# A change to a kernel

A Trainium2 kernel in raw Bass. Each change is traced through the code before it is run; then its result is given, and at the end why.

## The inputs

From the reference program:

~~~python
D_MODEL = 1024
BATCH = 1
SEQ = 1024
DEPTH = 1
DEC_BATCH = 8
DEC_SEQ = 4
PAST_LEN = 4096
PAGE_SIZE = 128
MIX_WIDTH = D_MODEL
NSA_WIDTH = MIX_WIDTH // 2
POOL_WIDTH = MIX_WIDTH - NSA_WIDTH
HEAD_DIM = 64
N_HEADS = NSA_WIDTH // HEAD_DIM
N_KV_HEADS = 2
GROUP = N_HEADS // N_KV_HEADS
ROPE_DIM = HEAD_DIM // 4
ROPE_THETA = 500000.0
CMP_BLOCK = 32
CMP_STRIDE = 16
CMP_HIDDEN = 256
SLC_BLOCK = 64
TOPK_BLOCKS = 16
WINDOW = 512
Q_BLOCK = 128
POOL_WINDOWS = (2, 4, 8, 16)
POOL_GROUP_WIDTH = POOL_WIDTH // len(POOL_WINDOWS)
POOL_STATE = max(POOL_WINDOWS) - 1
D_FF = 2816
RMS_EPS = 1e-6
FORCE_SCORE = 1e4
NEG_INF = -1e30
ATTN_SCALE = HEAD_DIM ** -0.5
KV_WIDTH = 2 * N_KV_HEADS * HEAD_DIM
OFF_KV_CMP = NSA_WIDTH
OFF_KV_SLC = OFF_KV_CMP + KV_WIDTH
OFF_KV_WIN = OFF_KV_SLC + KV_WIDTH
OFF_GATE = OFF_KV_WIN + KV_WIDTH
OFF_POOL = OFF_GATE + 3 * N_HEADS
IN_WIDTH = OFF_POOL + POOL_WIDTH
kernel_name = 'nsa_pool_macaron_hybrid_step'
~~~

The reference program's inputs, by name, type and shape:

~~~text
x_prompt: float32 [1, 1024, 1024]
x_sample: float32 [8, 4, 1024]
cache_kv_cmp: float32 [1, 320, 128, 2, 2, 64]
cache_kv_slc: float32 [1, 320, 128, 2, 2, 64]
page_table: int32 [8, 32]
state_kv_win: float32 [1, 8, 512, 2, 2, 64]
state_pool: float32 [1, 8, 15, 512]
n_ffn1: float32 [1, 1024]
w_ffn1_gate: float32 [1, 1024, 2816]
w_ffn1_up: float32 [1, 1024, 2816]
w_ffn1_down: float32 [1, 2816, 1024]
n_mix: float32 [1, 1024]
w_in: float32 [1, 1024, 1816]
w_cmp_k1: float32 [1, 2048, 256]
w_cmp_k2: float32 [1, 256, 64]
pe_cmp_k: float32 [1, 32, 64]
w_cmp_v1: float32 [1, 2048, 256]
w_cmp_v2: float32 [1, 256, 64]
pe_cmp_v: float32 [1, 32, 64]
w_pool: float32 [1, 4, 128, 128]
pool_scale: float32 [1, 512]
w_out: float32 [1, 1024, 1024]
n_ffn2: float32 [1, 1024]
w_ffn2_gate: float32 [1, 1024, 2816]
w_ffn2_up: float32 [1, 1024, 2816]
w_ffn2_down: float32 [1, 2816, 1024]
n_final: float32 [1024]
~~~

## The kernel

This version passes the check below. Parts that the changes do not touch are left out, as marked.

~~~python
from contextlib import ExitStack
import numpy as np
import concourse.bass as bass
from concourse import mybir
F32 = mybir.dt.float32
F32R = mybir.dt.float32r
I32 = mybir.dt.int32
ACT = mybir.ActivationFunctionType
ALU = mybir.AluOpType
AX = mybir.AxisListType
P = 128
BANK = 512
D_MODEL, SEQ, DEC_BATCH, DEC_SEQ = 1024, 1024, 8, 4
LOWS_AHEAD = 3
PAST_LEN, PAGE, WINDOW = 4096, 128, 512
N_SAMPLE = DEC_BATCH * DEC_SEQ
T = SEQ + N_SAMPLE
CHUNKS = 3
CH = T // CHUNKS
KT = D_MODEL // P
TT = SEQ // P + 1
D_FF = 2816
FT = D_FF // P
HD, N_HEADS, N_KV, GROUP = 64, 8, 2, 4
NSA_WIDTH, POOL_WIDTH, KV_WIDTH = 512, 512, 256
OFF_CMP, OFF_SLC, OFF_WIN, OFF_GATE = 512, 768, 1024, 1280
OFF_POOL = OFF_GATE + 3 * N_HEADS
IN_WIDTH = OFF_POOL + POOL_WIDTH
CMP_STRIDE, CMP_HIDDEN, CMP_BLOCK = 16, 256, 32
SLC_BLOCK = 64
POOL_WINDOWS = (2, 4, 8, 16)
POOL_STATE = 15
# ... lines 33 to 37 left out
        self.sem, self.n = sem, 0
# ... lines 39 to 44 left out
class Mem:
    def __init__(self, nc):
        self.nc, self.serial, self.stage_sems, self.ended_sems = nc, 0, [], []
    def sem(self, name):
        self.stage_sems.append(self.lasting_sem(name))
        return self.stage_sems[-1]
    def lasting_sem(self, name):
        self.serial += 1
        return self.nc.alloc_semaphore(name=f"{name}_{self.serial}")
# ... lines 54 to 62 left out
    def sb(self, stack, name, shape, dt=F32, side=None):
        self.serial += 1
        return stack.enter_context(self.nc.sbuf_tensor(f"{name}_{self.serial}", shape, dt, side=side))
    def ps(self, stack, name, shape=(P, BANK)):
        self.serial += 1
        return stack.enter_context(self.nc.psum_tensor(f"{name}_{self.serial}", list(shape), F32))
def product3(pe, out, w_hi, w_lo, x_hi, x_lo, first, last, onto=False):
# ... lines 70 to 74 left out
class LateNorm:
    def __init__(self, mem, scope, late_scope, K, name, side=None, lasting=False, folded=(), bare=False):
        self.K, self.folded = K, folded
        self.gain = mem.sb(scope, name + "_gain", [P, KT], side=side)
# ... lines 79 to 81 left out
        sem = mem.lasting_sem if lasting else mem.sem
        self.gain_in = sem(name + "_gain_in")
# ... lines 84 to 93 left out
    def load(self, sp, gain):
        sp.dma_start(self.gain[:], gain).then_inc(self.gain_in, 16)
    def square(self, act, xT, c):
        for k in range(0, KT, KT // 2):
            if c:
# ... lines 99 to 107 stand in the diff
        act.wait_ge(self.var_done, c + 1)
        act.activation(self.inv[:, chunk(c)], self.var_of(c), ACT.Sqrt).then_inc(self.root_done, 1)
    def folds(self, c):
# ... lines 111 to 133 left out
    def low(self, dve, xT, h_hi, h_lo, c, ks=range(KT)):
        dve.wait_ge(self.gain_in, 16)
        for k in ks:
            dve.wait_ge(self.hi_done, KT * c + k + 1)
            dve.scalar_tensor_tensor(h_lo[:, k, chunk(c)], xT[:, k, chunk(c)], self.gain[:, k:k + 1],
                                     h_hi[:, k, chunk(c)].bitcast(F32), ALU.mult, ALU.subtract).then_inc(self.lo_done, 1)
# ... lines 140 to 155 left out
class FinishRows:
    def __init__(self, mem, scope, K, xT, gain_row, y_prompt, y_sample):
        self.K, self.xT, self.gain_row, self.targets = K, xT, gain_row, (y_prompt, y_sample)
        self.gain = mem.sb(scope, "fin_gain", [P, D_MODEL])
# ... lines 160 to 162 left out
        self.gain_in, self.turned = mem.sem("fin_gain_in"), mem.sem("fin_turned")
# ... lines 164 to 177 left out
    def load(self, sp):
        sp.dma_start(self.gain[:], self.gain_row.to_broadcast([P, D_MODEL])).then_inc(self.gain_in, 16)
    def store(self, sp, t):
# ... lines 181 to 184 left out
        target = self.targets[0][t * P:t * P + n, :] if t < TT - 1 else self.targets[1]
        sp.dma_start(target, self.y[t][0:n, :]).then_inc(self.out_sem[t], 16)
    def wait_stored(self, sp):
        for sem in self.out_sem:
# ... lines 189 to 223 left out
    def invert_and_left(self, dve, t):
# ... lines 225 to 236 left out
        width = BANK if self.shared(t) else D_MODEL
        dve.scalar_tensor_tensor(y[0:n, 0:width], self.banks[t][0:n, 0:width], inv, self.gain[0:n, 0:width],
                                 ALU.mult, ALU.mult).then_inc(self.left_done, 1)
class TokenNorm:
    def __init__(self, mem, scope, early_scope, name, K, sums, inv):
        self.K, self.sums, self.inv = K, sums, inv
# ... lines 243 to 281 left out
    def take(self, act, i):
        first, last = 4 * P * i, min(4 * P * (i + 1), T)
        act.wait_ge(self.spread_done, min(4 * (i + 1), TT))
        act.activation(self.inv[:, first:last], self.banks[i][:, 0:last - first], ACT.Copy).then_inc(self.taken, 1)
def stage_ffn(nc, mem, K, xT, gain, w_gate, w_up, w_down, name, b_sum, copies=(), copied=None,
              ahead=None, finish=None, prepared=None):
    PAIRS = FT // 2
    KH = KT // 2
# ... lines 290 to 292 left out
    PLAIN_FORMS = (0, 4, 6, 7)
    PLACE_OF = {0: (0, 0), 4: (KH, 0), 5: (KH, 1), 6: (0, 1), 1: (0, 2), 3: (KH, 2)}
    HIGH_ORDER, LOW_ORDER = (1, 2, 3, 6), (2, 1, 3, 6)
    SUM_OF = {1: (0, 1), 2: (1, 2), 3: (0, 3), 5: (1, 4)}
# ... lines 297 to 301 left out
    wd_v = w_down.rearrange("(f p) n -> p f n", p=P)
    def order_of(q):
# ... lines 304 to 311 stand in the diff
        inv = norm.inv
        if finish:
            with ExitStack() as fin_scope:
                gain_row, y_prompt, y_sample, others_stored = finish
                fin = FinishRows(mem, fin_scope, K, xT, gain_row, y_prompt, y_sample)
# ... lines 317 to 325 left out
        with ExitStack() as landing:
            last_sum = mem.sb(landing, name + "_last_sum", [P, KH, CH])
        last_lo = mem.sb(scope, name + "_last_lo", [P, KH, CH], F32R)
        last_hi = mem.sb(scope, name + "_last_hi", [P, KH, CH], F32R)
        with ExitStack() as after:
            next_sq = mem.sb(after, name + "_next_sq", [P, KT, CH])
# ... lines 332 to 340 stand in the diff
            wd_raw = flat_w[:, 0:2 * D_MODEL].rearrange("p (s n) -> p s n", s=2)
            spare_temp = flat_w[:, 2 * D_MODEL:2 * D_MODEL + CH]
            wd_lo = wd_lo[:, 0:2 * D_MODEL].rearrange("p (s n) -> p s n", s=2)
        else:
            with ExitStack() as landing:
                wd_raw = mem.sb(landing, name + "_wd_raw", [P, 2, D_MODEL])[:]
            wd_lo = mem.sb(scope, name + "_wd_lo", [P, 2, D_MODEL], F32R)[:]
        base, fifth, far, near = [mem.sb(scope, f"{name}_{part}", [P, CH])[:] for part in ("base", "fifth", "far", "near")]
        above = spare_temp if ahead else mem.sb(scope, name + "_above", [P, CH])[:]
        third = norm.var[:]
        norm.tmp = above
        doubles = [mem.ps(scope, f"{name}_bank{i}", (P, 2 * BANK)) for i in range(4)]
        singles = [x[:, i * BANK:(i + 1) * BANK] for x in doubles for i in range(2)]
        bank_1, bank_6, bank_5, bank_7, bank_gate, bank_up = [x[:, 0:CH] for x in singles[2:8]]
        down_bank = [x[:, 0:CH] for x in singles[0:4]]
# ... lines 356 to 363 stand in the diff
                                                mem.sem(name + "_b_hi_done"), mem.sem(name + "_b_lo_done"))
        s_hi_done, s_lo_done = mem.sem(name + "_s_hi_done"), mem.sem(name + "_s_lo_done")
# ... lines 366 to 412 left out
        with nc.Block() as block:
            @block.gpsimd
            def _(pool):
                if copies:
                    pool.wait_ge(raw_landed[1][1], 32)
                for target, source in copies:
                    pool.dma_start(target, source).then_inc(copied, 16)
                if finish:
                    pool.wait_ge(fin.gain_in, 16)
# ... lines 422 to 425 left out
            def _(sp):
                def load_half(v, j, k, split):
                    if v:
                        sp.wait_ge(w_lo_done, 8 * v - 16 + split if v > 2 else 4 * v - 3 + 2 * j + k // KH)
                    sp.dma_start(gu_raw[:, j, k:k + KH], (wg_v, wu_v)[j][:, k:k + KH, v, :]).then_inc(
                        raw_landed[j][k // KH], 16)
                def load_raw(v):
                    load_half(v, 0, 0, 4)
                    load_half(v, 0, KH, 6)
                    load_half(v, 1, 0, 7)
                    load_half(v, 1, KH, 8)
                def load_down(q):
# ... lines 438 to 446 stand in the diff
                    if q + 1 < PAIRS:
                        load_raw(2 * q + 2)
                if finish:
                    sp.wait_ge(product_done, event(FT, 0))
                    fin.load(sp)
# ... lines 452 to 456 left out
                if ahead:
# ... lines 458 to 460 left out
                    sp.dma_start(next_load[0], next_load[1]).then_inc(next_landed, 16)
                    sp.wait_ge(next_norm.gain_in, 16)
            @block.scalar
            def _(act):
                def high_w(v, i):
# ... lines 466 to 468 left out
                    else:
                        act.wait_ge(raw_landed[RAW_OF[i][0]][RAW_OF[i][1] // KH], 16 * v + 16)
                    if n >= 4:
                        act.wait_ge(product_done, form_used(n - 4))
                    act.activation(w_hi[:, n % 4], form(i), ACT.Copy).then_inc(w_hi_done, 1)
                def scale(i, c, k0):
                    whole = operand(i)[0]
                    act.wait_ge(norm.gain_in, 16)
# ... lines 477 to 480 left out
                def high_b(i, count):
                    act.wait_ge(b_made, count)
                    whole, high, _ = operand(i)
                    act.activation(high, whole, ACT.Copy).then_inc(b_hi_done, 1)
                def high_s(k0):
                    for k in range(k0, k0 + KH):
                        act.activation(s_hi[:, k], xT[:, k, chunk(2)], ACT.Copy,
                                       scale=norm.gain[:, k:k + 1]).then_inc(s_hi_done, 1)
# ... lines 489 to 491 left out
                def high_a(g, c):
                    act.wait_ge(act_done[c], g + 1)
# ... lines 494 to 503 stand in the diff
                    token_norm.diagonals(act)
                high_s(0)
                high_s(KH)
                if prepared:
                    norm.square(act, xT, 2)
# ... lines 509 to 603 left out
            def _(dve):
                def sum_w(v, i):
                    gate_1, gate_2, up_1, up_2 = gu_raw[:, 0, 0:KH], gu_raw[:, 0, KH:KT], gu_raw[:, 1, 0:KH], gu_raw[:, 1, KH:KT]
                    at, count = SUM_OF[i]
# ... lines 608 to 629 left out
                def low_b(i):
                    whole, high, low = operand(i)
                    dve.wait_ge(b_hi_done, HIGH_ORDER.index(i) + 1)
                    dve.wait_ge(b_made, READ_BY[i])
                    dve.tensor_tensor(low, whole, high.bitcast(F32), ALU.subtract).then_inc(b_lo_done, 1)
# ... lines 635 to 642 left out
                def activate(g, c, up, ready, count):
                    dve.wait_ge(silu_scaled[c], g + 1)
                    dve.wait_ge(ready, count)
                    dve.tensor_tensor(gate_of[c], gate_of[c], up, ALU.mult).then_inc(act_done[c], 1)
# ... lines 647 to 661 left out
                def down_low(q):
                    dve.wait_ge(wd_hi_done, q + 1)
                    dve.tensor_tensor(wd_lo, wd_raw, wd_hi[:].bitcast(F32), ALU.subtract).then_inc(wd_split, 1)
                def first_tile():
# ... lines 666 to 674 stand in the diff
                    low_s(0)
                    low_s(KH)
                    if prepared:
# ... lines 678 to 691 left out
                    if prepared:
                        norm.invert(dve, 2)
                    activate(0, 1, bank_7, product_done, event(0, 4))
                    plain_gate(0, 2, bank_gate, 5)
# ... lines 696 to 701 stand in the diff
                    low_w(1, 7)
                    low_a(0, 2)
                def second_tile():
                    if not prepared:
# ... lines 706 to 838 left out
            def _(pe):
# ... lines 840 to 844 left out
                def strassen(g, i, which, out, opens):
                    if g == 2 and which in LOW_ORDER:
                        pe.wait_ge(b_lo_done, LOW_ORDER.index(which) + 1)
                    _, high, low = operand(which)
# ... lines 849 to 861 left out
                def first_tile():
                    for c in range(CHUNKS):
                        for j, bank in enumerate(((bank_1, bank_5, bank_gate)[c], (bank_6, bank_7, bank_up)[c])):
                            for k in range(KT):
# ... lines 866 to 872 left out
                                high, low = ((s_hi[:, k, :], s_lo[:, k, :]) if c == 2 else
# ... lines 874 to 883 left out
                def second_tile():
                    for slot in range(4):
                        j, half = slot // 2, slot % 2
                        pe.wait_ge(w_lo_done, 4 + slot + 1)
                        for c in (1, 0, 2):
# ... lines 889 to 891 left out
                            for part in range(KH):
                                k = KH * half + part
                                high, low = ((s_hi[:, k, :], s_lo[:, k, :]) if c == 2 else
# ... lines 895 to 989 left out
def stage_compress_prompt(nc, mem, K, packed, w1_first, w1_second, w2, bias, kc_out, vc_out, constants, narrow,
# ... lines 991 to 995 left out
    UNITS = KT // 2
    with ExitStack() as scope:
# ... lines 998 to 1005 left out
        rows = [mem.sb(scope, f"cp_rows{j}", [P, CMP_HIDDEN]) for j in range(2)]
# ... lines 1007 to 1014 left out
        turned, x_hi_done, x_ready = mem.sem("cp_turned"), mem.sem("cp_x_hi_done"), mem.sem("cp_x_ready")
# ... lines 1016 to 1020 left out
        with nc.Block() as block:
# ... lines 1022 to 1085 left out
            def _(pe):
# ... lines 1087 to 1133 left out
                for q in range(UNITS):
                    turn(0, q)
                pe.wait_ge(zeroed, 1)
                hidden_of(0, after_first)
                hidden_of(1, after_second)
# ... lines 1139 to 1145 stand in the diff
    SLOTS = CMP_BLOCK // CMP_STRIDE
    NF = CMP_HIDDEN // P
    UNITS = 2 * KT
    RING, AHEAD, XRING = 3, 2, 4
    ROW = CMP_STRIDE * KV_WIDTH
    N_PAGES = PAST_LEN // PAGE
    DIFF_EVEN, DIFF_ODD, ODD = 0, 1, 2
    TOTAL = NS * UNITS
    LAST = (NS - 1) * UNITS
    GELU_AFTER, SECOND_AFTER = AHEAD + 1, AHEAD + 2
# ... lines 1156 to 1158 left out
    turn_list, place = [], {}
# ... lines 1160 to 1174 left out
        place[x] = i
        taken_by_dve.append((taken_by_dve[-1] if i else 0) + (x[0] != "x" or x[2] == 0))
    with ExitStack() as scope:
        raw = trunk[:].rearrange("p k t -> p (k t)")[:, 0:2 * ROW].rearrange("p (h n) -> p h n", h=2)
        with ExitStack() as x_scope:
            x_in = [mem.sb(x_scope, f"cs_x_in{i}", [P, D_MODEL]) for i in range(XRING)]
        page_int = mem.sb(scope, "cs_page_int", [N_PAGES, NS], I32)
        page_float = mem.sb(scope, "cs_page_float", [N_PAGES, NS])
# ... lines 1183 to 1189 stand in the diff
        w1_lo = [mem.sb(scope, f"cs_w1_lo{j}", [P, 3, KT, CMP_HIDDEN], F32R) for j in range(2)]
        w2_sb = mem.sb(scope, "cs_w2", [P, 2, NF, HD])
        pe_sb = mem.sb(scope, "cs_pe", [P, 2, SLOTS * KT])
        x = [mem.sb(scope, f"cs_x{i}", [P, 3, WIDTH + 2]) for i in range(RING)]
        x_hi = [mem.sb(scope, f"cs_x_hi{i}", [P, 3, WIDTH + 2], F32R) for i in range(RING)]
        x_lo = [mem.sb(scope, f"cs_x_lo{i}", [P, 3, WIDTH + 2], F32R) for i in range(RING)]
# ... lines 1196 to 1203 stand in the diff
        index_landed, pages_ready = mem.sem("cs_index_landed"), mem.sem("cs_pages_ready")
        rows_done, rows_ready = mem.sem("cs_rows_done"), mem.sem("cs_rows_ready")
        w_landed = [mem.sem(f"cs_w_landed{j}") for j in range(2)]
        pe_landed, w2_landed = mem.sem("cs_pe_landed"), mem.sem("cs_w2_landed")
        raw_landed = [[mem.sem(f"cs_raw_landed{i}{h}") for h in range(2)] for i in range(2)]
        x_landed = [mem.sem(f"cs_x_landed{i}") for i in range(XRING)]
# ... lines 1210 to 1212 left out
        packed_done, turned, turn_taken = mem.sem("cs_packed_done"), mem.sem("cs_turned"), mem.sem("cs_turn_taken")
        x_half_taken, x_squared = mem.sem("cs_x_half_taken"), mem.sem("cs_x_squared")
        odd_done, x_hi_done = mem.sem("cs_odd_done"), mem.sem("cs_x_hi_done")
        diff_lo_done, odd_lo_done = mem.sem("cs_diff_lo_done"), mem.sem("cs_odd_lo_done")
# ... lines 1217 to 1223 stand in the diff
            return tile[:, m, 0:WIDTH].rearrange("p (g n) -> p g n", g=N_KV)
        mem.begin_stage()
        with nc.Block() as block:
            @block.sync
            def _(sp):
                def load_x(t):
                    if t < XRING:
                        sp.wait_ge(turned, place[("c", LAST + KT - 1)] + 1)
                    else:
                        sp.wait_ge(turned, place[("x", t - XRING, 1)] + 1)
                        sp.wait_ge(x_squared, t - XRING + 1)
                    if t < TT - 1:
                        sp.dma_start(x_in[t % XRING][:], x_prompt[t * P:(t + 1) * P, :]).then_inc(x_landed[t % XRING], 16)
                    else:
# ... lines 1238 to 1245 stand in the diff
                for j in range(2):
                    if j == 1:
                        for target, rows in constants:
                            sp.dma_start(target, rows).then_inc(constants_landed, 16)
                        for i in range(2):
                            sp.dma_start(pe_sb[:, i], pe_cols[i]).then_inc(pe_landed, 16)
                        for h in range(2):
                            sp.wait_ge(raw_landed[0][h], 16)
# ... lines 1254 to 1257 left out
                for b in range(NS - 2):
                    save(b)
# ... lines 1260 to 1268 stand in the diff
                    pool.tensor_tensor(whole[j][:, ODD, k0:k1], whole[j][:, 0, k0:k1], whole[j][:, 1, k0:k1],
                                       ALU.add).then_inc(w_summed, 1)
# ... lines 1271 to 1275 left out
                def gather(b, h):
                    if b:
                        pool.wait_ge(packed_done, 4 * b - 1 + h)
                    pool.indirect_dma_start(raw[:, h], None, source,
                                            bass.IndirectOffsetOnAxis(ap=rows_of[:, h, b:b + 1], axis=0)
                                            ).then_inc(raw_landed[b % 2][h], 16)
# ... lines 1282 to 1296 left out
            def _(act):
                def high_w1(j, k0, k1):
                    for m in range(3):
                        last = act.activation(w1_hi[j][:, m, k0:k1], whole[j][:, m, k0:k1], ACT.Copy)
                    last.then_inc(w_hi_done, 1)
                def pack(b, j, h):
                    act.wait_ge(raw_landed[b % 2][h], 16 * (b // 2 + 1))
# ... lines 1304 to 1310 stand in the diff
                    else:
                        act.wait_ge(mm_done, n // KT * (KT - 1) + n % KT + 1)
                def take_odd(n):
                    i, s = place[("c", n)], n % RING
                    act.wait_ge(turned, i + 1)
                    if n >= RING:
                        act.wait_ge(odd_lo_done, n - RING + 1)
                    act.activation(chunks_of(x[s], ODD), both(turn_bank[i % 2])[:, 1], ACT.Copy).then_inc(odd_done, 1)
                def high_x(n):
                    i, s = place[("c", n)], n % RING
                    act.wait_ge(turn_taken, taken_by_dve[i])
                    if n >= RING:
                        read(n - RING)
                    act.activation(x_hi[s][:], x[s][:], ACT.Copy).then_inc(x_hi_done, 1)
                def take_shared(b, j):
                    for f in range(NF):
# ... lines 1327 to 1329 left out
                        act.activation(shared[:, f], sum_bank[f][ODD][:, 0:WIDTH].rearrange("p (g n) -> p g n", g=N_KV),
                                       ACT.Copy).then_inc(shared_done, 1)
                def take_x_half(t):
                    i = place[("x", t, 1)]
                    rows = P if t < TT - 1 else N_SAMPLE
                    act.wait_ge(turned, i + 1)
                    act.activation(trunk[:, 4:8, t * P:t * P + rows],
                                   turn_bank[i % 2][:].rearrange("p (k n) -> p k n", k=4)[:, :, 0:rows],
                                   ACT.Copy).then_inc(x_half_taken, 1)
                def square_x(t):
                    rows = P if t < TT - 1 else N_SAMPLE
                    act.wait_ge(x_landed[t % XRING], 16 * (t // XRING + 1))
# ... lines 1342 to 1381 left out
            def _(dve):
# ... lines 1383 to 1387 left out
                def low_w1(j, k0, k1):
                    for m in range(3):
                        last = dve.tensor_tensor(w1_lo[j][:, m, k0:k1], whole[j][:, m, k0:k1],
                                                 w1_hi[j][:, m, k0:k1].bitcast(F32), ALU.subtract)
                    last.then_inc(w_split, 1)
                def take_chunks(n):
# ... lines 1394 to 1406 left out
                    dve.tensor_tensor(chunks_of(x[s], DIFF_ODD)[:, :, 0:PAIRS - 1], even[:, :, 1:PAIRS],
                                      odd[:, :, 0:PAIRS - 1], ALU.subtract).then_inc(turn_taken, 1)
# ... lines 1409 to 1413 left out
                def take_x(t):
                    i = place[("x", t, 0)]
                    rows = P if t < TT - 1 else N_SAMPLE
                    dve.wait_ge(turned, i + 1)
                    dve.tensor_copy(trunk[:, 0:4, t * P:t * P + rows],
                                    turn_bank[i % 2][:].rearrange("p (k n) -> p k n", k=4)[:, :, 0:rows]
                                    ).then_inc(turn_taken, 1)
                def add(b, j):
                    if 2 * b + j > 0:
                        dve.wait_ge(turned, place[("o", *divmod(2 * b + j - 1, 2))] + 1)
                    for f in range(NF):
# ... lines 1425 to 1432 left out
                        for m in (DIFF_EVEN, DIFF_ODD):
                            dve.wait_ge(sum_done, 3 * (NF * (2 * b + j) + f) + m + 2)
                            dve.tensor_tensor(hidden[:, f].rearrange("p g (n e) -> p e g n", e=2)[:, m],
                                              sum_bank[f][m][:, 0:WIDTH].rearrange("p (g n) -> p g n", g=N_KV),
                                              shared[:, f], ALU.add).then_inc(added, 1)
                def take_out(b, j):
                    i = place[("o", b, j)]
                    dve.wait_ge(turned, i + 1)
# ... lines 1441 to 1447 stand in the diff
                for h in range(2):
                    last = dve.tensor_scalar(rows_of[:, h], sum_bank[0][0][:, 0:NS], chunk_sb[:, h:h + 1], None, ALU.add)
                last.then_inc(rows_ready, 1)
                dve.wait_ge(constants_landed, 16 * len(constants))
                dve.tensor_scalar(pages[:], pages[:], 0, page_limit, ALU.max, ALU.min)
# ... lines 1453 to 1475 left out
            def _(pe):
                def room(i):
                    if i >= 2:
# ... lines 1479 to 1481 left out
                        else:
                            pe.wait_ge(turn_taken, taken_by_dve[i - 2])
                    return turn_bank[i % 2]
                def turn_chunks(n):
                    b, u = divmod(n, UNITS)
                    j, k = divmod(u, KT)
                    bank = room(place[("c", n)])
# ... lines 1489 to 1495 stand in the diff
                    tr.then_inc(turned, 1)
                def turn_x(t, half):
                    bank = room(place[("x", t, half)])
                    n = P if t < TT - 1 else N_SAMPLE
                    if half == 0:
                        pe.wait_ge(x_landed[t % XRING], 16 * (t // XRING + 1))
# ... lines 1502 to 1505 left out
                    tr.then_inc(turned, 1)
                def multiply(n):
                    b, u = divmod(n, UNITS)
                    j, k = divmod(u, KT)
                    s, first, last = n % RING, k == 0, k == KT - 1
# ... lines 1511 to 1515 left out
                    for f in range(NF):
                        for i, m in enumerate((ODD, DIFF_EVEN, DIFF_ODD)):
# ... lines 1518 to 1523 left out
                            width = WIDTH + 2 if b == 0 and m != ODD else WIDTH
# ... lines 1525 to 1561 left out
def stage_project(nc, mem, K, trunk, gain, w_in, z, z_sample, uT, outs, constants, state_pool, w_pool,
# ... lines 1563 to 1567 left out
    for first in range(0, OFF_POOL, QUARTER):
# ... lines 1569 to 1579 left out
    UNITS = [(i, m, c) for i in range(2) for m in range(2) for c in range(CHUNKS)]
    U = len(UNITS)
    UNITS += [(i, t, None) for i in range(2, len(GROUPS)) for t in range(TT)]
    at = {u: n for n, u in enumerate(UNITS)}
# ... lines 1584 to 1588 left out
    NS = DEC_BATCH * POOL_STATE
    maps_behind = {(2, 5): 0, (2, 8): 1, (3, 2): 2, (3, 6): 3}
    with ExitStack() as scope:
        norm.sq, norm.tmp = z[:, 0:KT, OFF_CMP:OFF_CMP + CH], z[:, 1, 864:864 + CH]
# ... lines 1593 to 1610 left out
        w_used, ahead, cmp_stored = mem.sem("in_w_used"), mem.sem("in_ahead"), mem.sem("in_cmp_stored")
# ... lines 1612 to 1617 left out
        landed, turned, rows_taken = mem.sem("pl_landed"), mem.sem("pl_turned"), mem.sem("pl_rows_taken")
# ... lines 1619 to 1627 left out
        with nc.Block() as block:
            @block.sync
            def _(sp):
                def load(i):
                    if i:
                        sp.wait_ge(w_split, KT * i)
                    at_column = 0
                    for start, n in GROUPS[i]:
                        sp.dma_start(w_raw[:, :, at_column:at_column + n],
                                     w_view[:, :, start:start + n]).then_inc(w_landed, 16)
                        at_column += n
# ... lines 1639 to 1657 left out
            def _(pool):
# ... lines 1659 to 1671 left out
                for n, (key, off) in enumerate((("cmp", OFF_CMP), ("slc", OFF_SLC), ("win", OFF_WIN))):
                    pool.wait_ge(rotated, n + 1)
                    pool.wait_ge(z_taken, TAKEN[group_with(off + KV_WIDTH - 1)])
                    first = 0 if key != "win" else (SEQ - WINDOW) // P
# ... lines 1676 to 1685 left out
            def _(act):
                def high(i):
                    n = WIDTHS[i]
                    if i == 0:
                        act.wait_ge(first_landed, 16)
                    else:
                        act.wait_ge(w_landed, LANDED[i])
                    for k in range(KT):
                        if i and k < KT - 1:
                            act.wait_ge(w_used, (KT - 1) * (i - 1) + k + 1)
                        elif i:
                            act.wait_ge(done, last_of[i - 1] + 1)
                        act.activation(w_hi[:, k, 0:n], w_raw[:, k, 0:n], ACT.Copy).then_inc(w_hi_done, 1)
# ... lines 1699 to 1740 left out
                def low(i):
                    n = WIDTHS[i]
                    for k in range(KT):
                        dve.wait_ge(w_hi_done, KT * i + k + 1)
                        dve.tensor_tensor(w_lo[:, k, 0:n], w_raw[:, k, 0:n], w_hi[:, k, 0:n].bitcast(F32),
                                          ALU.subtract).then_inc(w_split, 1)
# ... lines 1747 to 1923 left out
def stage_attend_prompt(nc, mem, K, z, kcp, vcp, mixT, saved_rows, loads_ahead, ahead, rows_out, copied,
# ... lines 1925 to 1934 left out
    RING = 2
# ... lines 1936 to 1960 left out
    at = {x: i for i, x in enumerate(order)}
# ... lines 1962 to 1993 left out
        turn_bank = [mem.ps(scope, f"at_turn_bank{i}") for i in range(2)]
        out_bank = [mem.ps(scope, f"at_out_bank{i}") for i in range(2)]
        kc_step, kc_ready = mem.sem("at_kc_step"), mem.sem("at_kc_ready")
        rows_saved, spread_landed = mem.sem("at_rows_saved"), mem.sem("at_spread_landed")
        dup_ready, turned, hi_done, split = (mem.sem("at_dup_ready"), mem.sem("at_turned"),
                                             mem.sem("at_hi_done"), mem.sem("at_split"))
# ... lines 2000 to 2073 left out
                def high(x):
                    i = at[x]
                    bank = turn_bank[i % 2]
                    act.wait_ge(turned, i + 1)
                    if x[0] == "k":
                        _, _, b, half = x
                        act.activation(kT_hi[:, b, half * BANK:(half + 1) * BANK], bank[:], ACT.Copy).then_inc(hi_done, 1)
                    elif x[0] == "q":
                        act.activation(q_split[:, x[1] % 2], bank[:].rearrange("p (r n) -> p r n", r=GROUP),
                                       ACT.Copy, scale=SCALE).then_inc(hi_done, 1)
                    elif x[0] == "v":
                        v, rows = products[x], rows_of(x)
                        if v >= RING:
                            act.wait_ge(pv_done, v - RING + 1)
                        act.activation(turned_hi[v % RING][0:rows, :], bank[0:rows, :], ACT.Copy).then_inc(hi_done, 1)
                    else:
                        if x[1]:
                            act.wait_ge(rows_saved, 16 * x[1])
                        act.activation(factor_rows[:], bank[0:ROWS, 0:P], ACT.Copy).then_inc(hi_done, 1)
# ... lines 2093 to 2138 left out
                def low(x):
                    i = at[x]
                    bank = turn_bank[i % 2]
                    dve.wait_ge(hi_done, i + 1)
                    if x[0] == "k":
                        _, _, b, half = x
                        out = (slice(None), b, slice(half * BANK, (half + 1) * BANK))
                        dve.tensor_tensor(kT_lo[out], bank[:], kT_hi[out].bitcast(F32), ALU.subtract).then_inc(split, 1)
                    elif x[0] == "q":
                        low_half = q_split[HD:2 * HD, x[1] % 2]
                        dve.scalar_tensor_tensor(
                            low_half, bank[HD:2 * HD, :].rearrange("p (r n) -> p r n", r=GROUP), SCALE,
                            low_half.bitcast(F32), ALU.mult, ALU.subtract).then_inc(split, 1)
                    elif x[0] == "v":
                        v, rows = products[x], rows_of(x)
                        dve.tensor_tensor(turned_lo[v % RING][0:rows, :], bank[0:rows, :],
                                          turned_hi[v % RING][0:rows, :].bitcast(F32), ALU.subtract).then_inc(split, 1)
                        if x in behind:
                            scale(*behind[x])
                    else:
                        dve.engine_nop().then_inc(split, 1)
# ... lines 2160 to 2347 left out
def stage_attend_sample(nc, mem, K, z_s, pages, cache_slc, state_win, kc, vc, gate, win_mask, ahead,
                        ahead_count, mixT, w_out, w_out_raw, w_out_landed, state_ahead, state_ahead_landed, vc_landed,
                        mask_landed):
    NP = PAST_LEN // PAGE
    HB = 2
    RQ = DEC_BATCH // HB
# ... lines 2354 to 2357 left out
    GP = BANK // P
    KG = NP // GP
    RING = 4
# ... lines 2361 to 2365 left out
    STEPS = ([("w", 0, None)] + [("p", 0, g) for g in range(5)] + [("w", 1, None)]
# ... lines 2367 to 2373 left out
    UNITS = [2 if kind == "w" else 1 for kind, _, _ in STEPS]
# ... lines 2375 to 2407 left out
        out_rows = [mem.sb(scope, f"as_out_rows{h}", [P, P]) for h in range(HB)]
# ... lines 2409 to 2819 left out
def stage_out_project(nc, mem, K, trunk, x_saved, w_out, w_raw_all, w_landed, mix_hi, mix_lo, norm, gain,
# ... lines 2821 to 2825 left out
    with ExitStack() as scope:
# ... lines 2827 to 2830 left out
        norm.sq = spare[:, 0:KT * CH].rearrange("p (k n) -> p k n", k=KT)
        norm.tmp = spare[:, KT * CH:(KT + 1) * CH]
# ... lines 2833 to 2839 left out
        with nc.Block() as block:
# ... lines 2841 to 2861 left out
            def _(act):
                def high(m):
                    act.wait_ge(w_landed[m % AHEAD], 16 * (m // AHEAD + 1))
                    act.activation(w_hi[m][:], w_raw[m % AHEAD], ACT.Copy).then_inc(w_hi_done, 1)
# ... lines 2866 to 2887 left out
            def _(dve):
                def low(m):
                    dve.wait_ge(w_hi_done, m + 1)
                    dve.tensor_tensor(w_lo[m][:], w_raw[m % AHEAD], w_hi[m][:].bitcast(F32),
                                      ALU.subtract).then_inc(w_split, 1)
# ... lines 2893 to 2955 left out
def stage_copy(nc, mem, pairs):
    copied = mem.sem("copied")
    with nc.Block() as block:
        @block.sync
        def _(sp):
            for target, source in pairs:
                sp.dma_start(target, source).then_inc(copied, 16)
            sp.wait_ge(copied, 16 * len(pairs))
def trunk_step(nc, x_prompt, x_sample, cache_cmp, cache_slc, page_table, state_win, state_pool,
# ... lines 2965 to 2971 left out
    kc_saved = nc.dram_tensor("kc_saved", [P, DEC_BATCH, PAST_LEN // CMP_STRIDE], F32).ap()
    vc_saved = nc.dram_tensor("vc_saved", [P, DEC_BATCH, 2, P], F32).ap()
# ... lines 2974 to 2980 left out
    with ExitStack() as whole:
        mem = Mem(nc)
        K = {"ident": mem.sb(whole, "ident", [P, P]), "ones": mem.sb(whole, "ones", [P, P])}
        pages = mem.sb(whole, "pages", [1, DEC_BATCH * n_pages], I32)
# ... lines 2985 to 2995 stand in the diff
                         state_win[0, b].rearrange("t c g d -> t (c g d)")[DEC_SEQ:WINDOW, :]) for b in range(DEC_BATCH)]
        state_copies.append((new_pool_sample[0, :, 0:POOL_STATE - DEC_SEQ, :], state_pool[0, :, DEC_SEQ:POOL_STATE, :]))
        states_copied = mem.lasting_sem("states_copied")
        projection = whole.enter_context(ExitStack())
        h_hi = mem.sb(projection, "in_h_hi", [P, KT, T], F32R, side="right")
        with ExitStack() as landing:
            f1_b_sum = mem.sb(landing, "f1_b_sum", [P, KT, T], side="right")
        h_lo = mem.sb(projection, "in_h_lo", [P, KT, T], F32R, side="right")
        in_norm = LateNorm(mem, projection, projection, K, "in", "right", True, (0,))
        with ExitStack() as landing:
            f1_wd_lo = mem.sb(landing, "f1_wd_lo", [P, KT * OFF_POOL // 4], F32R, side="right")
        in_w_raw = mem.sb(projection, "in_w_raw", [P, KT, OFF_POOL // 4], side="right")
        in_first_landed = mem.lasting_sem("in_first_landed")
# ... lines 3009 to 3016 stand in the diff
            with ExitStack() as scope_z:
                z = mem.sb(scope_z, "z", [P, TT, OFF_POOL])
                kcp = mem.sb(scope_z, "kcp", [P, SEQ // CMP_STRIDE])
                vcp = mem.sb(scope_z, "vcp", [P, P])
                for name, width in (("ident16", P), ("diagonal", P), ("edge", P), ("blocks", 120)):
                    K[name] = mem.sb(scope_z, name, [P, width], BF16)
                K["has_block"] = mem.sb(scope_z, "has_block", [P, 1])
                with ExitStack() as scope:
                    uT = mem.sb(scope, "uT", [P, 4, T])
                    packed = uT[:].rearrange("p k t -> p (k t)")[:, 0:CMP_STRIDE * KV_WIDTH].rearrange(
                        "p (j g s d) -> p j g s d", j=2, g=N_KV, s=CMP_STRIDE)
                    packed = [packed[:, j] for j in range(2)]
                    w1_ahead = trunk[:, 0:4, :].rearrange("p k t -> p (k t)")[:, 0:2 * KT * CMP_HIDDEN].rearrange(
                        "p (s k f) -> p s k f", s=CMP_BLOCK // CMP_STRIDE, k=KT)
                    with ExitStack() as inner:
                        for name, shape in (("cos", [P, TT, 8]), ("sin", [P, TT, 8]), ("inv_count", [P, 4, 16])):
                            K[name] = mem.sb(inner, name, shape)
                        constants = [(K["cos"][:], c_cos), (K["sin"][:], c_sin), (K["inv_count"][:], c_inv_count)]
# ... lines 3035 to 3052 left out
                gate = mem.sb(late, "gate", [P, 2, 3], side="right")
# ... lines 3054 to 3092 left out
            f2_landed = [[mem.lasting_sem(f"f2_{matrix}_landed{h}") for h in range(2)] for matrix in ("gate", "up")]
# ... lines 3094 to 3099 left out
        stage_ffn(nc, mem, K, trunk, n_ffn2, w2_gate[0], w2_up[0], w2_down[0], "f2", f2_b_sum,
                  prepared=(f2_h_hi, f2_h_lo, f2_norm, f2_gu_raw, f2_landed),
# ... lines 3102 to 3159 left out
        args.append(nc.dram_tensor(name, a.shape, mybir.dt.from_np(a.dtype), kind="ExternalInput").ap())
    for i, shape in enumerate(_OUTS):
# ... lines 3162 to 3165 left out
~~~

## The check

Each version is built for the chip and then run in the instruction-level simulator with its race detector on. The run must end, and the outputs must be finite and agree with the reference within bounds. A version can fail by a data race, a semaphore race, a deadlock, NaN or inf, wrong values, a read of memory that it has not written, or a refusal by the build. The simulator fills memory that was never written with NaN and refuses most reads of bytes that still belong to an earlier tile.

## Change 1, to the kernel above

~~~diff
--- before.py
+++ after.py
@@ -99,9 +99,9 @@
                 act.wait_ge(self.sum_done, 2 * c if c - 1 in self.folded else 2 * c - 1 + (k > 0))
             act.activation(self.sq[:, k:k + KT // 2], xT[:, k:k + KT // 2, chunk(c)],
                            ACT.Square).then_inc(self.sq_done, 1)
-    def high(self, act, xT, h_hi, c):
+    def high(self, act, xT, h_hi, c, ks=range(KT)):
         act.wait_ge(self.gain_in, 16)
-        for k in range(KT):
+        for k in ks:
             act.activation(h_hi[:, k, chunk(c)], xT[:, k, chunk(c)], ACT.Copy,
                            scale=self.gain[:, k:k + 1]).then_inc(self.hi_done, 1)
     def root(self, act, c):
@@ -304,8 +304,8 @@
         return (1, 0, 2) if q < PAIRS - 1 else (0, 1, 2)
     with ExitStack() as scope:
         if ahead:
-            h_hi, h_lo, next_norm, next_gain, next_w, wd_lo, next_load, next_landed, token_sums = ahead
-            norm = LateNorm(mem, scope, scope, K, name, bare=True)
+            h_hi, h_lo, next_norm, next_gain, next_w, wd_lo, next_load, next_landed, token_sums, first = ahead
+            norm, gu_raw, w_sum, first_landed, rows_saved = first
             norm.inv, norm.var = next_norm.inv, next_norm.var
         else:
             h_hi, h_lo, norm, gu_raw, first_landed = prepared
@@ -332,9 +332,8 @@
         s_hi = mem.sb(scope, name + "_s_hi", [P, KT, CH], F32R)
         s_lo = mem.sb(scope, name + "_s_lo", [P, KT, CH], F32R)
         wd_hi = mem.sb(scope, name + "_wd_hi", [P, 2, D_MODEL], F32R)
-        w_sum = mem.sb(scope, name + "_w_sum", [P, 2, KH, P])
-        if not prepared:
-            gu_raw = mem.sb(scope, name + "_gu_raw", [P, 2, KT, P])
+        if prepared:
+            w_sum = mem.sb(scope, name + "_w_sum", [P, 2, KH, P])
         spare_temp = None
         if ahead:
             flat_w = next_w[:].rearrange("p k n -> p (k n)")
@@ -356,8 +355,7 @@
         sum_bank = singles[0]
         if ahead:
             token_norm.banks = (singles[0], singles[1], singles[0])
-        raw_landed = first_landed if prepared else [[mem.sem(f"{name}_{matrix}_landed{h}") for h in range(2)]
-                                                    for matrix in ("gate", "up")]
+        raw_landed = first_landed
         w_summed, w_hi_done, w_lo_done = (mem.sem(name + "_w_summed"), mem.sem(name + "_w_hi_done"),
                                           mem.sem(name + "_w_lo_done"))
         scaled, b_made, b_hi_done, b_lo_done = (mem.sem(name + "_scaled"), mem.sem(name + "_b_made"),
@@ -438,9 +436,6 @@
                     if q:
                         sp.wait_ge(down_done, DOWNS * q)
                     sp.dma_start(wd_raw, wd_v[:, 2 * q:2 * q + 2, :]).then_inc(wd_landed, 16)
-                if not prepared:
-                    norm.load(sp, gain)
-                    load_raw(0)
                 for q in range(PAIRS):
                     load_down(q)
                     load_raw(2 * q + 1)
@@ -494,10 +489,10 @@
                     if g >= 2:
                         act.wait_ge(down_done, DOWNS * (g // 2))
                     act.activation(a_hi[:, g % 2, chunk(c)], gate_of[c], ACT.Copy).then_inc(a_hi_done[c], 1)
-                if not prepared:
-                    norm.high(act, xT, h_hi, 0)
-                for i in PLAIN_FORMS:
+                for n, i in enumerate(PLAIN_FORMS):
                     high_w(0, i)
+                    if not prepared and n < 2:
+                        norm.high(act, xT, h_hi, 0, range(KH * n, KH * n + KH))
                 if not prepared:
                     token_norm.root(act)
                     norm.high(act, xT, h_hi, 1)
@@ -666,9 +661,10 @@
                     dve.wait_ge(norm.gain_in, 16)
                     if not prepared:
                         token_norm.mean_square(dve)
-                        norm.low(dve, xT, h_hi, h_lo, 0)
-                    for i in PLAIN_FORMS:
+                    for n, i in enumerate(PLAIN_FORMS):
                         low_w(0, i)
+                        if not prepared and n < 2:
+                            norm.low(dve, xT, h_hi, h_lo, 0, range(KH * n, KH * n + KH))
                     if not prepared:
                         token_norm.invert(dve)
                         norm.low(dve, xT, h_hi, h_lo, 1)
@@ -696,6 +692,8 @@
                     low_a(0, 1)
                     low_w(1, 0)
                     low_w(1, 4)
+                    if not prepared:
+                        dve.wait_ge(rows_saved, 32 * (DEC_BATCH // 2))
                     rescale(0, 2)
                     activate(0, 2, bank_up, product_done, event(0, 6))
                     low_w(1, 6)
@@ -1139,7 +1137,8 @@
                 flip(1)
                 second(1)
 def stage_compress_sample(nc, mem, K, page_rows, spread, chunk_of, source, w1, w2, pe_cols, bias, kc_saved, vc_saved,
-                          constants, trunk, x_prompt, x_sample, pages, page_limit, token_sums):
+                          constants, trunk, x_prompt, x_sample, pages, page_limit, token_sums,
+                          first_packed, last_out, last_saved, next_loads):
     NS, N_CHUNKS = DEC_BATCH, PAST_LEN // CMP_STRIDE
     PAIRS = N_CHUNKS // 2
     WIDTH = N_KV * PAIRS
@@ -1183,7 +1182,7 @@
         spread_sb = mem.sb(scope, "cs_spread", [N_PAGES, P])
         chunk_sb = mem.sb(scope, "cs_chunk", [P, 2])
         rows_of = mem.sb(scope, "cs_rows_of", [P, 2, NS], I32)
-        packed = [mem.sb(scope, f"cs_packed{i}", [P, N_KV, CMP_STRIDE, HD]) for i in range(4)]
+        packed = [first_packed] + [mem.sb(scope, f"cs_packed{i}", [P, N_KV, CMP_STRIDE, HD])[:] for i in range(1, 4)]
         w1_hi = [mem.sb(scope, f"cs_w1_hi{j}", [P, 3, KT, CMP_HIDDEN], F32R) for j in range(2)]
         with ExitStack() as landing:
             whole = [mem.sb(landing, f"cs_w1_whole{j}", [P, 3, KT, CMP_HIDDEN]) for j in range(2)]
@@ -1196,8 +1195,8 @@
         shared = mem.sb(scope, "cs_shared", [P, NF, N_KV, PAIRS])
         hidden = mem.sb(scope, "cs_hidden", [P, NF, N_KV, N_CHUNKS])
         squares = mem.sb(scope, "cs_squares", [P, D_MODEL])
-        kc_out = [mem.sb(scope, f"cs_kc{i}", [P, N_CHUNKS]) for i in range(2)]
-        vc_out = [mem.sb(scope, f"cs_vc{i}", [P, 2 * P]) for i in range(2)]
+        kc_out = [mem.sb(scope, "cs_kc", [P, N_CHUNKS])[:], last_out[:, 0:N_CHUNKS]]
+        vc_out = [mem.sb(scope, "cs_vc", [P, 2 * P])[:], last_out[:, N_CHUNKS:N_CHUNKS + 2 * P]]
         turn_bank = [mem.ps(scope, f"cs_turn{i}") for i in range(2)]
         sum_bank = [[mem.ps(scope, f"cs_sum{f}{m}") for m in range(3)] for f in range(NF)]
         constants_landed = mem.sem("cs_constants_landed")
@@ -1217,7 +1216,7 @@
         mm_done, sum_done = mem.sem("cs_mm_done"), mem.sem("cs_sum_done")
         shared_done = mem.sem("cs_shared_done")
         added, gelu_done = mem.sem("cs_added"), mem.sem("cs_gelu_done")
-        saved = [mem.sem(f"cs_saved{i}") for i in range(2)]
+        saved = [mem.sem("cs_saved"), last_saved]
         def both(bank):
             return bank[:].rearrange("p (g e n) -> p e g n", e=2, g=N_KV)
         def chunks_of(tile, m):
@@ -1238,8 +1237,8 @@
                         sp.dma_start(x_in[t % XRING][0:N_SAMPLE, :], x_sample).then_inc(x_landed[t % XRING], 16)
                 def save(b):
                     sp.wait_ge(turn_taken, taken_by_dve[place[("o", b, 1)]])
-                    sp.dma_start(kc_saved[:, b, :], kc_out[b % 2][:]).then_inc(saved[b % 2], 16)
-                    sp.dma_start(vc_saved[:, b].rearrange("p t n -> p (t n)"), vc_out[b % 2][:]).then_inc(saved[b % 2], 16)
+                    sp.dma_start(kc_saved[:, b, :], kc_out[b % 2]).then_inc(saved[b % 2], 16)
+                    sp.dma_start(vc_saved[:, b].rearrange("p t n -> p (t n)"), vc_out[b % 2]).then_inc(saved[b % 2], 16)
                 sp.dma_start(page_int[:], page_rows).then_inc(index_landed, 16)
                 sp.dma_start(spread_sb[:], spread).then_inc(index_landed, 16)
                 sp.dma_start(chunk_sb[:], chunk_of).then_inc(index_landed, 16)
@@ -1260,9 +1259,12 @@
                 save(NS - 2)
                 for t in range(TT):
                     load_x(t)
+                    if t == XRING - 1:
+                        sp.wait_ge(turned, place[("c", LAST + KT - 1)] + 1)
+                        for target, rows, landed in next_loads:
+                            sp.dma_start(target, rows).then_inc(landed, 16)
                 save(NS - 1)
-                for i in range(2):
-                    sp.wait_ge(saved[i], 32 * (NS // 2))
+                sp.wait_ge(saved[0], 32 * (NS // 2))
             @block.gpsimd
             def _(pool):
                 def sum_w1(j, k0, k1):
@@ -1304,7 +1306,7 @@
                     if b:
                         act.wait_ge(turned, place[("c", UNITS * (b - 1) + KT * j + KT - 1)] + 1)
                     rows = raw[:, h].rearrange("p (s j g d) -> p j g s d", s=CMP_STRIDE, j=2, g=N_KV)
-                    act.activation(packed[2 * j + h][:], rows[:, j], ACT.Copy).then_inc(packed_done, 1)
+                    act.activation(packed[2 * j + h], rows[:, j], ACT.Copy).then_inc(packed_done, 1)
                 def read(n):
                     if n % KT == KT - 1:
                         act.wait_ge(sum_done, 3 * NF * (n // KT + 1))
@@ -1441,7 +1443,7 @@
                     if b >= 2:
                         dve.wait_ge(saved[b % 2], 32 * (b // 2))
                     out = kc_out[b % 2] if j == 0 else vc_out[b % 2]
-                    dve.tensor_copy(out[:], turn_bank[i % 2][:, 0:N_CHUNKS]).then_inc(turn_taken, 1)
+                    dve.tensor_copy(out, turn_bank[i % 2][:, 0:N_CHUNKS]).then_inc(turn_taken, 1)
                 dve.wait_ge(index_landed, 48)
                 dve.tensor_copy(page_float[:], page_int[:]).then_inc(pages_ready, 1)
                 dve.wait_ge(rows_done, 1)
@@ -1489,7 +1491,7 @@
                     if k == 0:
                         pe.wait_ge(packed_done, 4 * b + 2 * j + 2)
                     for h in range(2):
-                        rows = packed[2 * j + h][:].rearrange("p g (k s) d -> p g k (s d)", s=2)
+                        rows = packed[2 * j + h].rearrange("p g (k s) d -> p g k (s d)", s=2)
                         for g in range(N_KV):
                             at = (2 * g + h) * PAIRS
                             tr = pe.transpose(bank[:, at:at + PAIRS], rows[:, g, k, :], K["ident"][:])
@@ -2985,11 +2987,24 @@
         cmp_bias = mem.sb(whole, "cmp_bias", [P, 2 * CMP_HIDDEN // P])
         trunk = mem.sb(whole, "trunk", [P, KT, T])
         token_sums = mem.sb(whole, "token_sums", [P, TT])
+        first = whole.enter_context(ExitStack())
+        f1_norm = LateNorm(mem, first, first, K, "f1", lasting=True, bare=True)
+        f1_gu_raw = mem.sb(first, "f1_gu_raw", [P, 2, KT, P])
+        f1_w_sum = mem.sb(first, "f1_w_sum", [P, 2, KT // 2, P])
+        f1_landed = [[mem.lasting_sem(f"f1_{matrix}_landed{h}") for h in range(2)] for matrix in ("gate", "up")]
+        rows_saved = mem.lasting_sem("cs_last_saved")
+        f1_loads = [(f1_norm.gain[:], n_ffn1, f1_norm.gain_in)]
+        f1_loads += [(f1_gu_raw[:, j, 4 * h:4 * h + 4],
+                      w[0].rearrange("(k p) (f n) -> p k f n", p=P, n=P)[:, 4 * h:4 * h + 4, 0, :], f1_landed[j][h])
+                     for j, w in enumerate((w1_gate, w1_up)) for h in range(2)]
         stage_compress_sample(nc, mem, K, page_columns, c_spread, c_chunk_of,
                               cache_cmp[0].rearrange("a (c s) k g d -> (a c) (s k g d)", s=CMP_STRIDE), *cmp_weights, cmp_bias, kc_saved, vc_saved,
                               [(K["ident"][:], c_ident), (K["ones"][:], c_ones), (pages[:], page_table)],
                               trunk, x_prompt[0], x_sample.rearrange("b t n -> (b t) n"), pages,
-                              cache_slc.shape[1] - 1, token_sums)
+                              cache_slc.shape[1] - 1, token_sums,
+                              f1_gu_raw[:].rearrange("p j k n -> p (j k n)").rearrange(
+                                  "p (g s d) -> p g s d", g=N_KV, s=CMP_STRIDE),
+                              f1_w_sum[:].rearrange("p i k n -> p (i k n)"), rows_saved, f1_loads)
         mem.end_stage()
         win_rows = WINDOW - DEC_SEQ
         state_copies = [(new_win_sample[0, b].rearrange("t c g d -> t (c g d)")[0:win_rows, :],
@@ -3009,8 +3024,10 @@
         first_w = (in_w_raw[:, :, 0:POOL_WIDTH // 2],
                    w_in[0].rearrange("(k p) n -> p k n", p=P)[:, :, OFF_POOL:OFF_POOL + POOL_WIDTH // 2])
         stage_ffn(nc, mem, K, trunk, n_ffn1, w1_gate[0], w1_up[0], w1_down[0], "f1", f1_b_sum,
-                  state_copies, states_copied, (h_hi, h_lo, in_norm, n_mix, in_w_raw, f1_wd_lo, first_w, in_first_landed, token_sums))
+                  state_copies, states_copied, (h_hi, h_lo, in_norm, n_mix, in_w_raw, f1_wd_lo, first_w, in_first_landed, token_sums,
+                   (f1_norm, f1_gu_raw, f1_w_sum, f1_landed, rows_saved)))
         mem.end_stage()
+        first.close()
         ahead, rows_copied = mem.lasting_sem("loaded_ahead"), mem.lasting_sem("rows_copied")
         with ExitStack() as mixer, ExitStack() as late:
             z_sample = mem.sb(mixer, "z_sample", [P, OFF_POOL])
~~~

### Trace

1. The hunks in order.
- `high(... ks=range(KT))`: iteration range of the ACT gain product.
- `ahead` gains `first`: norm, `gu_raw`, `w_sum`, landing semaphores and `rows_saved` come from outside.
- `w_sum` is allocated inside only if `prepared`; `gu_raw` never is; `raw_landed = first_landed`.
- SP: `norm.load` and `load_raw(0)` removed.
- ACT and DVE: `high_w(0, i)`/`low_w(0, i)` interleaved with halves of `norm.high`/`norm.low`, chunk 0.
- DVE: new wait `rows_saved >= 32 * (DEC_BATCH // 2)`.
- `stage_compress_sample`: four new arguments; `packed[0]` is `first_packed`; `kc_out[1]`, `vc_out[1]` are slices of `last_out`; `saved[1]` is `last_saved`; the final wait covers `saved[0]` only.
- SP issues `next_loads` after `load_x(3)`; `[:]` dropped on several operands.
- `trunk_step`: a scope `first` holds `f1_norm`, `f1_gu_raw` and `f1_w_sum`, closed after the ffn1 stage; the semaphores are lasting.

2. Shapes of the aliases. `f1_gu_raw` is [P, 2, 8, 128] = 2048 fp32 = 8192 B; `first_packed` is viewed as g=2, s=16, d=64, also 2048. `f1_w_sum` is [P, 2, 4, 128] = 1024 fp32; `last_out` is used from 0 to 256 + 256 = 512. Both fit, and dtypes agree. The former tile slots passed to `tensor_copy` and `activation` are now APs, so dropping `[:]` is consistent.

3. Does the early load of `f1_gu_raw` overwrite `packed[0]` while it is read? `packed[2 * j + h]` with j=0, h=0 is read by `turn_chunks` for units with u < KT. The last is n = LAST + 7 = 112 + 7 = 119. `sp.wait_ge(turned, place[("c", LAST + KT - 1)] + 1)` stands before the `next_loads`. The PE finishes matmuls in program order, so all j=0 reads are over. This one is ordered.

4. `rows_saved`. `saved[1]` counts b = 1, 3, 5, 7, two DMAs of 16 each: 4 * 32 = 128. The new wait asks 32 * 4 = 128, the full count, so all reads of `f1_w_sum` by the saves are done once it passes. Within the compress stage `dve.wait_ge(saved[b % 2], 32 * (b // 2))` at b=7 asks 96, after b=1, 3, 5. That matches. Whether `sum_w` first writes after this wait depends on left-out lines of `first_tile` and `second_tile`; the printed part up to the wait has only `low_w`, `low_a`, `activate` and similar.

5. What stands in the SBUF under `x_in`? The code allocates `x_in` in `x_scope`: four tiles [P, 1024] of 4096 B, 16384 B per partition from the base of the scope. `x_scope` then ends, and the next allocations reuse that space on purpose: `page_int` 32 B, `page_float` 32 B, `spread_sb` 512 B, `chunk_sb` 8 B, `rows_of` 64 B. That is 648 B, a little more with alignment. Then `packed`.

6. Layout before the change, from the base: `packed[0]` about 648 to 8840, `packed[1]` about 8840 to 17032. `x_in` ends at 16384, so it covers only `packed[0]` and `packed[1]`, the two j=0 buffers. Hence the guard in `load_x` for t < XRING: `sp.wait_ge(turned, place[("c", LAST + KT - 1)] + 1)`, the last j=0 transpose.

7. Layout after: `packed[0]` lives in `f1_gu_raw`, outside the scope. The comprehension allocates i = 1, 2, 3: `packed[1]` about 648 to 8840, `packed[2]` about 8840 to 17032. `x_in[2]` is 8192 to 12288 and `x_in[3]` is 12288 to 16384. So `x_in[2]` overlaps `packed[2]` over some 3.4 KB and `x_in[3]` lies wholly inside it. Alignment of the small tiles moves these bounds by tens of bytes only.

8. Who reads `packed[2]`? It is j=1, h=0: `turn_chunks(n)` for n = 120 to 127 of the last sequence reads `rows[:, g, k, :]` of `packed[2 * j + h]`. These are transposes after unit 119. The `load_x` guard is still unit 119.

9. Is there another wait that closes it? The SP stream after `save(0..5)` is `save(NS - 2)`, then `for t in range(TT): load_x(t)`. `save(6)` waits for `turn_taken` of `place[("o", 6, 1)]`. By `GELU_AFTER = 3` and `SECOND_AFTER = 4` that output turn is meant to follow sequence 6 by a few units, although the list-building lines are left out; it does not stand for the end of sequence 7. `load_x(2)` and `load_x(3)` take the branch `t < XRING`, so there is no wait on `x_squared` or on x turns. The new wait after t == 3 repeats unit 119 and comes after these loads. Nothing names unit LAST + UNITS - 1 = 127.

10. By hand: `turned` reaches unit 119's value; SP issues x_in[0], [1], [2], [3] back to back, each 512 KiB. By the fixed cost of about 2 µs the Trainium skill's DMA page gives, they land within some microseconds, while the PE has eight j=1 units left, each with four transposes and a set of split products. The DMA write of `x_in[3]` and the PE read of `packed[2]` in units 120 to 127 are unordered, and in practice overlap. ACT's write `pack(7, 1, 0)` to `packed[2]` is not shown to precede the load either. If the bytes did arrive early, the transposes would turn rows of x.

11. `x_in[0]` covers `page_int`, `spread_sb`, `rows_of` and `packed[1]`: the last uses of the first three precede unit 119, since every gather had to land before its pack, and `packed[1]` is last read by unit 119 itself, which the guard names. `x_in[1]` lies in `packed[1]`, j=0, done. Those stay sound.

12. The ffn side. ACT runs `high_w(0,0)`, high k 0-3, `high_w(0,4)`, high k 4-7; DVE follows in the same order, `low` waiting for `hi_done` k + 1. No cycle. The removed loads are replaced by five `f1_loads`, each 16 on its own semaphore, matching `16 * v + 16` at v=0. Those semaphores are lasting. Space: the compress stage grows by roughly 2 KB plus the gain; the total cannot be formed.

13. Forecast: moving `packed[0]` out shifts `packed[2]` under `x_in[2]` and `x_in[3]`, while the guard still covers only the j=0 transposes. The first thing met should be the race between the x loads and the PE reads of `packed[2]`. Wrong values would be a later consequence of the same overlap.

Verdict before the run: it fails with a data race (chance of passing: 6 in 100).

### Result

The version was refused by the build.

~~~text
AssertionError: ran out of SBUF while allocating tensor cs_vc_58 (dt.float32[128, 256]); need 1024B, have 672B (base=228672, top=229344)
  line 3180, in kernel: trunk_step(nc, *args)
  line 3000, in trunk_step: stage_compress_sample(nc, mem, K, page_columns, c_spread, c_chunk_of,
  line 1199, in stage_compress_sample: vc_out = [mem.sb(scope, "cs_vc", [P, 2 * P])[:], last_out[:, N_CHUNKS:N_CHUNKS + 2 * P]]
  line 65, in sb: return stack.enter_context(self.nc.sbuf_tensor(f"{name}_{self.serial}", shape, dt, side=side))
~~~

## Trying a fix

The build needs 1024 B for `cs_vc` and has 672 B, 352 B short. Change 1 keeps `f1_w_sum`, 4096 B per partition, and the norm outside; `packed[0]` costs the same outside as inside, and only 2048 B of output rows move out. The stage so grows by 2048 B plus the norm. Yet `last_out` uses 512 of 1024 columns. The other 512 hold exactly `cs_kc` and `cs_vc`; `saved[0]` is awaited before the stage ends, so nothing later is touched.

Steps 7 to 9 show a second slip that the refusal hid: `x_in` reaches `packed[2]`. Lending `f1_gu_raw` to `packed[2]` instead keeps both j=0 buffers under `x_in`. The early loads must then wait for unit LAST + UNITS - 1, after all x loads, so that the wait holds none back.

~~~diff
--- before.py
+++ after.py
@@ -1183,5 +1183,6 @@
         chunk_sb = mem.sb(scope, "cs_chunk", [P, 2])
         rows_of = mem.sb(scope, "cs_rows_of", [P, 2, NS], I32)
-        packed = [first_packed] + [mem.sb(scope, f"cs_packed{i}", [P, N_KV, CMP_STRIDE, HD])[:] for i in range(1, 4)]
+        packed = [mem.sb(scope, f"cs_packed{i}", [P, N_KV, CMP_STRIDE, HD])[:] for i in (0, 1, 3)]
+        packed.insert(2, first_packed)
         w1_hi = [mem.sb(scope, f"cs_w1_hi{j}", [P, 3, KT, CMP_HIDDEN], F32R) for j in range(2)]
         with ExitStack() as landing:
@@ -1196,6 +1197,6 @@
         hidden = mem.sb(scope, "cs_hidden", [P, NF, N_KV, N_CHUNKS])
         squares = mem.sb(scope, "cs_squares", [P, D_MODEL])
-        kc_out = [mem.sb(scope, "cs_kc", [P, N_CHUNKS])[:], last_out[:, 0:N_CHUNKS]]
-        vc_out = [mem.sb(scope, "cs_vc", [P, 2 * P])[:], last_out[:, N_CHUNKS:N_CHUNKS + 2 * P]]
+        kc_out = [last_out[:, i * BANK:i * BANK + N_CHUNKS] for i in range(2)]
+        vc_out = [last_out[:, i * BANK + N_CHUNKS:(i + 1) * BANK] for i in range(2)]
         turn_bank = [mem.ps(scope, f"cs_turn{i}") for i in range(2)]
         sum_bank = [[mem.ps(scope, f"cs_sum{f}{m}") for m in range(3)] for f in range(NF)]
@@ -1260,8 +1261,7 @@
                 for t in range(TT):
                     load_x(t)
-                    if t == XRING - 1:
-                        sp.wait_ge(turned, place[("c", LAST + KT - 1)] + 1)
-                        for target, rows, landed in next_loads:
-                            sp.dma_start(target, rows).then_inc(landed, 16)
+                sp.wait_ge(turned, place[("c", LAST + UNITS - 1)] + 1)
+                for target, rows, landed in next_loads:
+                    sp.dma_start(target, rows).then_inc(landed, 16)
                 save(NS - 1)
                 sp.wait_ge(saved[0], 32 * (NS // 2))
~~~

Without `cs_kc` and `cs_vc` the stage ends at 228672 - 1024 = 227648, below the top of 229344. `x_in` again covers only buffers that its guard names, and the early loads follow the last transpose of `packed[2]`. No x load stands behind the new wait, so it should close no cycle. Remaining risk: the first write of `w_sum` against the `rows_saved` wait, and the space of the ffn stage, both resting on left-out lines. Chance of passing: 77 in 100.

The patched version passed the check.

The run confirms that the stage fits and that the check passes; it was not run on a chip. The patch cures the overflow. The buffer swap, also right by the printed layout, was not tested alone. The early loads now start later, behind every x load and unit 127; the gain's load needs neither. "only buffers that its guard names" is false: `x_in[0]` also covers `page_int` to `rows_of`. The `w_sum` risk rested on left-out lines.

## Why change 1 failed

The deciding rule comes from the message: a tensor must fit between base and top. Every tile alive during a stage counts at its full size, whatever part of it the stage aliases. Before the change these lines were safe because `gu_raw`, `w_sum` and the norm were allocated in the later ffn scope, and the compress stage did not carry them.

On a chip. The build refuses this version, so no program exists and nothing reaches a chip.

The trace in hindsight. Step 12 failed: it found "roughly 2 KB plus the gain" and then declared that "the total cannot be formed". The stage's allocations are printed.

Unpadded, the tensors outside are 35892 B (taking 32 pages per sequence, as `N_PAGES` gives), and `first` adds at least 12320 B. The stage up to `cs_kc` takes 163808 B: 648 for the small tiles, 24576 for the three `packed` tiles, 98304 `w1_hi` and `w1_lo`, 1152 for `w2_sb` and `pe_sb`, 27864 for the nine x tiles, 10240 for `shared`, `hidden` and `squares`, and 1024 for `cs_kc`. With `cs_vc` this makes 213044 B. The Trainium skill's SBUF page leaves about 208 KiB, about 212,800 B, after the descriptor scratch: about 200 B over even before padding. The version before stands at 210964 B, so at most about 1,900 B were free against at least 2080 B of growth.

Step 13 then ranked a race first, though the build comes earlier. The overlap of `x_in[2]` and `x_in[3]` with `packed[2]` follows from the printed order, but no run showed it. The patched version lacks it: `packed[2]` is now the outside buffer, so of the packed buffers `x_in` again covers only `packed[0]` and `packed[1]`.

To carry over. When a change makes buffers of one stage live through another, add up in bytes all tiles alive during that other stage, those outside its scope included, against the usable SBUF, and count each hoisted tile at its full size, not at the part that the stage aliases.
